# Reordered projection fills in the mixing rounds, attention output moved one slot later, and store semaphores given a starting credit

A Trainium2 kernel in raw Bass, reviewed for correctness before it was run.

## The reference

~~~python
import jax, jax.numpy as jnp
from jax import lax
import numpy as np
D_MODEL = 1024
BATCH = 1
SEQ = 1024
DEPTH = 1
HEAD_DIM = 64
N_HEADS_DIL = 8
N_HEADS_SB = 8
DIL_WIDTH = N_HEADS_DIL * HEAD_DIM
SB_WIDTH = N_HEADS_SB * HEAD_DIM
DIL_PATTERNS = ((128, 1), (512, 4), (2048, 16))
BLOCK = 128
ROPE_THETA = 500000.0
ROPE_DIM = HEAD_DIM // 4
N_MEM = 256
N_HEADS_MEM = 4
MEM_HEAD_DIM = 128
MEM_WIDTH = N_HEADS_MEM * MEM_HEAD_DIM
D_FF = -(-(8 * D_MODEL) // (3 * 256)) * 256
IN_COLS = 3 * DIL_WIDTH + 3 * SB_WIDTH + 2 * D_MODEL
RMS_EPS = 1e-6
MAX_POS_OFFSET = 1024
kernel_name = "hybrid_dilated_stickbreak_gated_block"
def _rmsnorm(x, g):
    xf = x.astype(jnp.float32)
    y = xf * lax.rsqrt(jnp.mean(xf * xf, axis=-1, keepdims=True) + RMS_EPS)
    return (y * g.astype(jnp.float32)).astype(x.dtype)
def _partial_rope(x, positions):
    half = ROPE_DIM // 2
    inv_freq = ROPE_THETA ** (-jnp.arange(half, dtype=jnp.float32) / half)
    ang = positions.astype(jnp.float32)[:, None, :, None] * inv_freq
    cos, sin = jnp.cos(ang), jnp.sin(ang)
    xf = x.astype(jnp.float32)
    x1, x2 = xf[..., :half], xf[..., half:ROPE_DIM]
    out = jnp.concatenate([x1 * cos - x2 * sin, x2 * cos + x1 * sin, xf[..., ROPE_DIM:]], axis=-1)
    return out.astype(x.dtype)
def _dilated_pattern(q, k, v, window, dilation):
    B, H, S, hd = q.shape
    L = S // dilation
    n_back = window // dilation
    C = BLOCK
    nb = -(-L // C)
    Lp = nb * C
    def to_stream(t):
        t = t.reshape(B, H, L, dilation, hd).transpose(0, 1, 3, 2, 4)
        t = jnp.pad(t, ((0, 0), (0, 0), (0, 0), (0, Lp - L), (0, 0)))
        return t.reshape(B, H, dilation, nb, C, hd)
    def with_prev(t):
        prev = jnp.pad(t, ((0, 0), (0, 0), (0, 0), (1, 0), (0, 0), (0, 0)))[:, :, :, :-1]
        return jnp.concatenate([prev, t], axis=4)
    qs = to_stream(q)
    kb = with_prev(to_stream(k))
    vb = with_prev(to_stream(v)).astype(jnp.float32)
    s = jnp.einsum('bhrnqd,bhrnkd->bhrnqk', qs, kb,
                   preferred_element_type=jnp.float32) * (hd ** -0.5)
    i = jnp.arange(C)[:, None]
    j = jnp.arange(2 * C)[None, :]
    dist = C + i - j
    band = (dist >= 0) & (dist <= n_back)
    in_cur = j >= C
    blk = jnp.arange(nb)[:, None, None]
    valid = band[None] & ((blk > 0) | in_cur[None])
    s = jnp.where(valid, s, -jnp.inf)
    m = jnp.max(s, axis=-1, keepdims=True)
    p = jnp.exp(s - m)
    den = jnp.sum(p, axis=-1)
    o = jnp.einsum('bhrnqk,bhrnkd->bhrnqd', p, vb) / den[..., None]
    lse = m[..., 0] + jnp.log(den)
    def from_stream(t):
        rest = t.shape[5:]
        t = t.reshape((B, H, dilation, Lp) + rest)[:, :, :, :L]
        t = jnp.moveaxis(t, 2, 3)
        return t.reshape((B, H, S) + rest)
    return from_stream(o), from_stream(lse)
def _dilated_attention(q, k, v):
    outs, lses = [], []
    for window, dilation in DIL_PATTERNS:
        o, lse = _dilated_pattern(q, k, v, window, dilation)
        outs.append(o)
        lses.append(lse)
    alpha = jax.nn.softmax(jnp.stack(lses, axis=0), axis=0)
    return jnp.einsum('gbhs,gbhsd->bhsd', alpha, jnp.stack(outs, axis=0))
def _stick_breaking(q, k, v):
    B, H, S, hd = q.shape
    nb = S // BLOCK
    qb = q.reshape(B, H, nb, BLOCK, hd).transpose(2, 0, 1, 3, 4)
    vf = v.astype(jnp.float32)
    kpos = jnp.arange(S)
    def block(args):
        qi, bi = args
        z = jnp.einsum('bhqd,bhkd->bhqk', qi, k,
                       preferred_element_type=jnp.float32) * (hd ** -0.5)
        qpos = bi * BLOCK + jnp.arange(BLOCK)
        strict = kpos[None, :] < qpos[:, None]
        log1m = jnp.where(strict, jax.nn.log_sigmoid(-z), 0.0)
        between = lax.cumsum(log1m, axis=3, reverse=True) - log1m
        a = jnp.where(strict, jnp.exp(jax.nn.log_sigmoid(z) + between), 0.0)
        return jnp.einsum('bhqk,bhkd->bhqd', a, vf)
    o = lax.map(block, (qb, jnp.arange(nb)))
    return o.transpose(1, 2, 0, 3, 4).reshape(B, H, S, hd)
def _memory_attention(hn, mem_n, w_q, w_kv, w_o):
    B, S, _ = hn.shape
    q = (hn @ w_q).reshape(B, S, N_HEADS_MEM, MEM_HEAD_DIM)
    kv = mem_n @ w_kv
    k = kv[..., :MEM_WIDTH].reshape(B, N_MEM, N_HEADS_MEM, MEM_HEAD_DIM)
    v = kv[..., MEM_WIDTH:].reshape(B, N_MEM, N_HEADS_MEM, MEM_HEAD_DIM)
    s = jnp.einsum('bshd,bmhd->bhsm', q, k,
                   preferred_element_type=jnp.float32) * (MEM_HEAD_DIM ** -0.5)
    p = jax.nn.softmax(s, axis=-1)
    o = jnp.einsum('bhsm,bmhd->bshd', p, v.astype(jnp.float32))
    return o.reshape(B, S, MEM_WIDTH).astype(hn.dtype) @ w_o
def _swiglu(n, w_gate, w_up, w_down):
    return (jax.nn.silu(n @ w_gate) * (n @ w_up)) @ w_down
def setup_inputs(seed: int = 0) -> dict:
    key = jax.random.key(seed)
    ks = jax.random.split(key, 20)
    def w(k, shape):
        return jax.random.normal(k, shape, jnp.float32) * (shape[-2] ** -0.5)
    def gain(k, shape):
        return 1.0 + 0.01 * jax.random.normal(k, shape, jnp.float32)
    x = jax.random.normal(ks[0], (BATCH, SEQ, D_MODEL), jnp.float32)
    mem = jax.random.normal(ks[1], (BATCH, N_MEM, D_MODEL), jnp.float32)
    offs = jax.random.randint(ks[2], (BATCH, 1), 0, MAX_POS_OFFSET, dtype=jnp.int32)
    positions = offs + jnp.arange(SEQ, dtype=jnp.int32)[None, :]
    return {
        "x": x,
        "mem": mem,
        "positions": positions,
        "g_mix": gain(ks[3], (DEPTH, D_MODEL)),
        "w_in": w(ks[4], (DEPTH, D_MODEL, IN_COLS)),
        "w_up_a": w(ks[5], (DEPTH, DIL_WIDTH, D_MODEL)),
        "w_up_b": w(ks[6], (DEPTH, SB_WIDTH, D_MODEL)),
        "w_out": w(ks[7], (DEPTH, D_MODEL, D_MODEL)),
        "g_mem_q": gain(ks[8], (DEPTH, D_MODEL)),
        "g_mem_kv": gain(ks[9], (DEPTH, D_MODEL)),
        "w_q_mem": w(ks[10], (DEPTH, D_MODEL, MEM_WIDTH)),
        "w_kv_mem": w(ks[11], (DEPTH, D_MODEL, 2 * MEM_WIDTH)),
        "w_o_mem": w(ks[12], (DEPTH, MEM_WIDTH, D_MODEL)),
        "g_ffn": gain(ks[13], (DEPTH, D_MODEL)),
        "w_ffn_gate": w(ks[14], (DEPTH, D_MODEL, D_FF)),
        "w_ffn_up": w(ks[15], (DEPTH, D_MODEL, D_FF)),
        "w_ffn_down": w(ks[16], (DEPTH, D_FF, D_MODEL)),
        "g_final": gain(ks[17], (D_MODEL,)),
    }
def reference(x, mem, positions, g_mix, w_in, w_up_a, w_up_b, w_out, g_mem_q, g_mem_kv,
              w_q_mem, w_kv_mem, w_o_mem, g_ffn, w_ffn_gate, w_ffn_up, w_ffn_down, g_final):
    B, S, _ = x.shape
    split_at = list(np.cumsum([DIL_WIDTH, DIL_WIDTH, DIL_WIDTH,
                               SB_WIDTH, SB_WIDTH, SB_WIDTH, D_MODEL]))
    def heads(t, nh):
        return t.reshape(B, S, nh, HEAD_DIM).transpose(0, 2, 1, 3)
    def merge(t):
        return t.transpose(0, 2, 1, 3).reshape(B, S, -1).astype(x.dtype)
    h = x
    for l in range(DEPTH):
        n = _rmsnorm(h, g_mix[l])
        proj = n @ w_in[l]
        qa, ka, va, qb, kb, vb, gate_a, gate_b = jnp.split(proj, split_at, axis=-1)
        qa = _partial_rope(heads(qa, N_HEADS_DIL), positions)
        ka = _partial_rope(heads(ka, N_HEADS_DIL), positions)
        o_a = merge(_dilated_attention(qa, ka, heads(va, N_HEADS_DIL)))
        o_b = merge(_stick_breaking(heads(qb, N_HEADS_SB), heads(kb, N_HEADS_SB),
                                    heads(vb, N_HEADS_SB)))
        mixed = (jax.nn.sigmoid(gate_a) * (o_a @ w_up_a[l])
                 + jax.nn.sigmoid(gate_b) * (o_b @ w_up_b[l]))
        h = h + mixed @ w_out[l]
        h = h + _memory_attention(_rmsnorm(h, g_mem_q[l]), _rmsnorm(mem, g_mem_kv[l]),
                                  w_q_mem[l], w_kv_mem[l], w_o_mem[l])
        h = h + _swiglu(_rmsnorm(h, g_ffn[l]), w_ffn_gate[l], w_ffn_up[l], w_ffn_down[l])
    return _rmsnorm(h, g_final)
_drawn_inputs = setup_inputs
def setup_inputs(seed=0):
    import zlib
    import numpy as np
    out = dict(_drawn_inputs(seed))
    spreads = {}
    factors = {'g_mix': 8.0, 'g_mem_q': 8.0, 'g_mem_kv': 8.0, 'g_ffn': 7.79, 'g_final': 5.751}
    for name, (base, spread) in spreads.items():
        noise = np.random.default_rng([zlib.crc32(name.encode()), seed]).standard_normal(out[name].shape)
        drawn = base * np.exp(spread * noise) if base else spread * noise
        out[name] = __import__('jax').numpy.asarray(drawn.astype(out[name].dtype))
    for name, factor in factors.items():
        out[name] = (out[name] * factor).astype(out[name].dtype)
    return out
~~~

## The kernel before

This version passed the check below.

Parts that the change does not touch are left out, as marked.

~~~python
from contextlib import ExitStack
import concourse.bass as bass
from concourse import mybir
ALU = mybir.AluOpType
ACT = mybir.ActivationFunctionType
F32 = mybir.dt.float32
F32R = mybir.dt.float32r
I32 = mybir.dt.int32
AX_X = mybir.AxisListType.X
P = 128
T = 1024
D = 1024
KT = D // P
HALF = 512
NB = T // P
HD = 64
PAIRS = 4
NM = 256
MH = 4
FF = 2816
FPAIRS = FF // P // 2
EPS = 1e-6
TINY = -1.0e30
NEG_MAX = -3.0e38
TILES_IN = 10
N_TILES = PAIRS * TILES_IN + KT + KT + MH + 2 * MH + KT // 2 + 6 * FPAIRS
G_MIX, G_MEMQ, G_MEMKV, G_FFN, G_FINAL = (KT * n for n in range(5))
UNITS = 32
ORDER = [(h, (b if h == 0 else NB - 1 - b)) for b in range(NB) for h in range(2)]
LAG = 3
SLOTS = UNITS + 4
class Plan:
    def __init__(self, names, passes, transposes):
        self.names = names
        self.units = {n: 2 * k for k, n in enumerate(names)}
        self.tile = {n: k for k, n in enumerate(m for m in names if m[0] != "T")}
        self.fill = [[] for _ in range(SLOTS)]
        self.end = {}
        todo = [(n, half, p) for n in names for half in range(2) for p in (range(3) if n[0] != "T" else (None,))]
        t_slots = list(transposes)
        for s in range(SLOTS):
            left = passes[s]
            while todo and (left or todo[0][2] is None):
                n, half, p = todo[0]
                if p is None:
                    if t_slots[0] > s:
                        break
                    t_slots.pop(0)
                else:
                    left -= 1
                self.fill[s].append(todo.pop(0))
                if p in (2, None):
                    self.end[(n, half)] = s
        assert not todo and not t_slots
        self.after = {"dve": [[] for _ in range(SLOTS + 3)], "act": [[] for _ in range(SLOTS + 3)]}
        def then(engine, slot, *what):
            self.after[engine][slot].append(what)
        for (n, half), s in self.end.items():
            if n[0] == "T":
                then("act", s + 1, "v_hi", n, half)
                then("dve", s + 1, "v_lo", n, half)
            else:
                then("dve", s + 1, "read", n, half)
        for n in names:
            s = self.end[(n, 1)]
            if n in ("KB", "QB"):
                then("act", s + 2, "hi", n)
                then("dve", s + 3, "lo", n)
            elif n in ("QA", "KA"):
                then("act", s + 2, "swap", n)
                then("dve", s + 3, "rope", n)
                then("act", s + 4, "hi", n)
                then("dve", s + 5, "lo", n)
            elif n[0] == "G":
                then("act", min(s + 2, SLOTS), "store", n)
ROUND = Plan(("KB", "QB", "VB", "G0", "TB", "G1", "QA", "KA", "VA", "G2", "TA", "G3"),
             [2] * 10 + [1] * 4 + [0] + [1] * 4 + [2] * 13 + [0] + [2] * 3, (13, 15, 31, 33))
LAST = Plan(("KB", "QB", "VB", "TB", "G0", "G1", "G2", "G3"),
            [1] * 12 + [2] * 3 + [0] * 3 + [2] * 6 + [1] * 12, (16, 16))
RAW = {"QA": 0, "KA": 1, "VA": 2, "KB": 0, "QB": 1, "VB": 2, "G0": 0, "G1": 1, "G2": 0, "G3": 1}
SPLIT_NUMBER = {"KB": 3, "QB": 4, "QA": 5, "KA": 6, "TB": 3, "TA": 5}
HEAD_UNITS = 8
HEAD_TILES = 3
def blk(n, size=P):
    return slice(n * size, (n + 1) * size)
def build(nc, xT, memT, positions, gains, weights, ident_d, rope_d, bias_d, mask_d, outT):
    with ExitStack() as ctx:
        gates_d = nc.dram_tensor("gates_scratch", [2 * KT, P, T], F32, kind="Internal").ap()
        o_d = nc.dram_tensor("o_scratch", [KT, P, T], F32, kind="Internal").ap()
        def sem(name):
            return ctx.enter_context(nc.semaphore(name))
        def keep(name, shape, dt):
            return ctx.enter_context(nc.sbuf_tensor(name, shape, dt))
        stage = keep("w_stage", [P, 2, KT * P], F32)
        w_hi = keep("w_hi", [P, 2, KT * P], F32R)
        w_lo = keep("w_lo", [P, 2, KT * P], F32R)
        n_hi = keep("n_hi", [P, KT, T], F32R)
        n_lo = keep("n_lo", [P, KT, T], F32R)
        rms = keep("rms", [P, T], F32)
        ident = keep("ident", [P, P], F32)
        mean_w = keep("mean_w", [P, P], F32)
        gain = keep("gain", [P, 5 * KT], F32)
        eps_col = keep("eps_col", [P, 1], F32)
        rope_c = keep("rope_c", [P, 2], F32)
        stat = keep("stat", [P, 4, 4], F32)
        def phase(*tensors):
            with ExitStack() as p:
                return [p.enter_context(nc.sbuf_tensor(n, s, d)) for n, s, d in tensors]
# ... lines 109 to 113 left out
        (sin_t, cos_t, qkA_q_hi, qkA_q_lo, qkA_k_hi, qkA_k_lo, qkB_q_hi, qkB_q_lo, qkB_k_hi,
         qkB_k_lo, vA, vB, pt_hi, pt_lo, rows, e_row, r_row, raw, swap, bias_A, mask_B,
         o_low, o_sum) = phase(
            ("sin_m", [P, T], F32), ("cos_m", [P, T], F32),
            *[(f"qk{n}", [P, T], F32R) for n in range(8)],
            ("vA", [P, NB, 2, 2, HD], F32R), ("vB", [P, NB, 2, 2, HD], F32R),
            ("pt_hi", [P, T], F32R), ("pt_lo", [P, T], F32R),
            ("rows", [P, 4, T], F32), ("e_row", [P, 2, T], F32), ("r_row", [P, T], F32),
            ("raw", [P, 3, T], F32), ("swap", [P, T], F32),
            ("bias_A", [P, T], F32), ("mask_B", [P, P], F32),
            ("o_low", [HD, 2, P], F32), ("o_sum", [HD, 2, P], F32))
        qk = {"A": (qkA_q_hi, qkA_q_lo, qkA_k_hi, qkA_k_lo), "B": (qkB_q_hi, qkB_q_lo, qkB_k_hi, qkB_k_lo)}
        v_of = {"A": vA, "B": vB}
# ... lines 127 to 143 left out
        ps = ctx.enter_context(nc.psum_tensor("ps", [P, 8, HALF], F32))
# ... lines 145 to 157 left out
        qk_hi_s, qk_lo_s, vt_hi_s = sem("qk_hi"), sem("qk_lo"), sem("vt_hi")
        gate_out = [sem("gate_out0"), sem("gate_out1")]
        logits_full, logits_free = sem("logits_full"), sem("logits_free")
        max_ready, exp_ready, pA_ready, pB_ready = sem("max_ready"), sem("exp_ready"), sem("pA_ready"), sem("pB_ready")
        abs_ready, soft_ready, arg_ready = sem("abs_ready"), sem("soft_ready"), sem("arg_ready")
        pt_full, pt_hi_s, pt_lo_s, av_full = sem("pt_full"), sem("pt_hi_s"), sem("pt_lo_s"), sem("av_full")
        o_low_s, o_sum_s, o_out = sem("o_low_s"), sem("o_sum_s"), [sem("o_out0"), sem("o_out1")]
        o_in, o_hi_s, o_lo_s = [sem("o_in0"), sem("o_in1")], sem("o_hi_s"), sem("o_lo_s")
        g_in, g_ready = [sem("g_in0"), sem("g_in1")], sem("g_ready")
# ... lines 167 to 178 left out
        B_MIX = 2
        B_ROUND = B_MIX + HEAD_UNITS
        BANKS_ROUND = 2 * len(ROUND.names)
        B_GATED = B_ROUND + (PAIRS - 1) * BANKS_ROUND + 2 * len(LAST.names)
        B_OUT = B_GATED + 4 * KT
        B_QM = B_OUT + 2 * KT
        B_KV = B_QM + 2 * MH
        B_OM = B_KV + 2 * MH
        B_FF = B_OM + 2 * KT
        B_FF_LOOP = B_FF + 8
        B_END = B_FF_LOOP + 24 * (FPAIRS - 1)
        W_GATED = PAIRS * TILES_IN
        W_OUT = W_GATED + KT
        W_QM = W_OUT + KT
        W_KV = W_QM + MH
        W_OM = W_KV + 2 * MH
        W_FF = W_OM + KT // 2
        W_FF_LOOP = W_FF + 4
        W_END = W_FF_LOOP + 6 * (FPAIRS - 1)
# ... lines 198 to 233 left out
        def _(pe):
            def passes(bank, units, mv_hi, mv_lo, which, ks, first, last):
                n = 0
                total = len(which) * len(ks)
                for p in which:
                    w = w_lo if p == 2 else w_hi
                    mv = mv_lo if p == 1 else mv_hi
                    for k in ks:
                        b, c = units(k)
                        ins = pe.matmul(bank, w[:, b, c:c + P], mv(k), start=(first and n == 0),
                                        stop=(last and n == total - 1))
                        if n == 0:
                            lead = ins
# ... lines 247 to 265 left out
            def unit_pass(tile_number, buffer, half, p, banks_read):
# ... lines 267 to 270 left out
                lead, last = product(ps[:, half, :], buffer, half, (p,))
                if p == 0 and half == 0:
                    lead.then_inc(w_begun, 1)
                if p == 2:
                    last.then_inc(bank_full, 1)
            def v_transposes(first_bank, unit, half, v_read):
                pe.wait_ge(bank_free, first_bank + (unit - 1))
                pe.wait_ge(bank_free, v_read)
                for n in range(4):
                    ins = pe.transpose(ps[:, half, blk(n)], raw[:, 2, blk(half * 4 + n)], ident[:])
                ins.then_inc(bank_full, 1)
            def round_(i, plan):
                base = i * UNITS
                bank = i * BANKS_ROUND + B_ROUND
                def logits(u):
# ... lines 286 to 302 left out
                def transposes(u):
                    if u < 16:
                        pe.wait_ge(pA_ready, i * 16 + (u + 1))
                    else:
                        pe.wait_ge(pB_ready, i * 16 + (u - 15))
                    if u:
                        pe.wait_ge(pt_lo_s, base + u)
                    for kb in range(ORDER[u % 16][1] + 1):
                        ins = pe.transpose(ps_t[:, blk(kb)], rows[:, u % 4, blk(kb)], ident[:])
                    ins.then_inc(pt_full, 1)
                def attend(u):
                    hd, qb = ORDER[u % 16]
                    v = v_of["AB"[u // 16]]
                    if u == 0:
                        pe.wait_ge(bank_free, bank)
                    if u == 16:
                        pe.wait_ge(bank_free, bank + (plan.units["TB"] + 2))
                    pe.wait_ge(pt_lo_s, base + (u + 1))
                    if u >= 2:
                        pe.wait_ge(o_sum_s, base + (u - 1))
                    n = 0
                    for kb in range(qb + 1):
                        for part in (pt_hi, pt_lo):
                            ins = pe.matmul(ps[:, 6 + u % 2, 0:P], v[:, kb, hd, :, :].rearrange("p a d -> p (a d)"),
                                            part[:, blk(kb)], start=(n == 0), stop=(n == 2 * qb + 1))
                            n += 1
                    ins.then_inc(av_full, 1)
                for s in range(SLOTS):
                    if s < UNITS:
                        logits(s)
                    if 0 <= s - LAG < UNITS:
                        transposes(s - LAG)
                    for name, half, p in plan.fill[s]:
                        unit = plan.units[name] + half
                        if p is None:
                            v_transposes(bank, unit, half, bank + (plan.units["V" + name[1]] + 2))
                        else:
                            tile = HEAD_TILES + plan.tile[name]
                            unit_pass(i * TILES_IN + (tile + 1), tile % 2, half, p, bank + (unit - 1))
                    if 0 <= s - LAG < UNITS:
                        attend(s - LAG)
            for tile in range(3):
                for half in range(2):
                    for p in range(3):
                        unit_pass(tile + 1, tile % 2, half, p, B_MIX + max(0, 2 * tile + half - 1))
            for half in range(2):
                v_transposes(B_MIX, 6 + half, half, B_MIX + 6)
            with pe.Fori(0, PAIRS - 1) as i:
                round_(i, ROUND)
            round_(PAIRS - 1, LAST)
            pe.wait_ge(o_lo_s, KT)
            pe.wait_ge(bank_free, B_GATED)
            with pe.Fori(0, KT // 2) as i:
                for b in range(2):
                    begin_tile(i * 2 + (W_GATED + b + 1))
                    for c in range(4):
                        half, m = c // 2, c % 2
                        n = 4 * b + c
                        pe.wait_ge(bank_free, i * 8 + (B_GATED + n - 3))
                        lead, last = passes(
                            ps[:, n % 4, :], lambda k: (b, k * P), lambda k: n_hi[:, k, blk(half, HALF)],
                            lambda k: n_lo[:, k, blk(half, HALF)], (0, 1, 2), range(4 * m, 4 * m + 4), True, True)
                        if c == 0:
                            lead.then_inc(w_begun, 1)
                        last.then_inc(bank_full, 1)
            pe.wait_ge(m_lo_s, 2 * KT)
            with pe.Fori(0, KT // 2) as i:
                for b in range(2):
                    begin_tile(i * 2 + (W_OUT + b + 1))
                    for half in range(2):
                        n = 2 * b + half
# ... lines 374 to 396 left out
            for t in range(2 * MH):
# ... lines 398 to 403 left out
                else:
                    for mt in range(2):
                        n = 0
                        for a, w in ((mg_hi, w_hi), (mg_lo, w_hi), (mg_hi, w_lo)):
                            for k in range(KT):
                                last = pe.matmul(bank[:, blk(mt)], a[:, k, blk(mt)], w[:, t % 2, blk(k)],
                                                 start=(n == 0), stop=(n == 3 * KT - 1))
                                if mt == 0 and n == 0:
                                    lead = last
                                n += 1
# ... lines 414 to 418 left out
            MU = MH * NB
# ... lines 420 to 470 left out
            def down(tile, buffer, start, ring_at):
                for n in range(KT):
# ... lines 473 to 475 left out
                    for half in range(2):
                        c = 2 * n + half
                        pe.wait_ge(bank_free, start + (c - 3))
                        lead, last = passes(
# ... lines 480 to 482 left out
                            (0, 1, 2), range(2), True, True)
                        if n % 4 == 0 and half == 0:
                            lead.then_inc(w_begun, 1)
                        last.then_inc(bank_full, 1)
# ... lines 487 to 505 left out
        def _(act):
# ... lines 507 to 531 left out
            act.activation(sin_t[:], rnd[:, 0, :], ACT.Sin).then_inc(sin_ready, 1)
            act.wait_ge(ang_ready, 2)
            act.activation(cos_t[:], rnd[:, 1, :], ACT.Sin).then_inc(sin_ready, 1)
            act.wait_ge(sin_ready, 2)
            act.dma_start(bias_A[:], bias_d).then_inc(bias_in, 16)
            act.dma_start(mask_B[:], mask_d).then_inc(bias_in, 16)
            act.preload_act_table_set("natural_log_exp_and_others")
            def swap_dma(n, src):
                for head in (0, HD):
                    for to, of in ((0, 8), (8, 0)):
                        act.dma_start(swap[head + to:head + to + 8, :], raw[head + of:head + of + 8, src, :]
                                      ).then_inc(swap_in[n], 16)
            def round_hi(name):
                m, which = name[1], name[0]
                act.activation(qk[m][0 if which == "Q" else 2][:], raw[:, RAW[name], :], ACT.Copy).then_inc(qk_hi_s, 1)
            def v_hi(m, half, bank_filled):
                act.wait_ge(bank_full, bank_filled)
                act.activation(v_of[m][:, blk(half, 4), :, 0, :],
                               ps[:, half, :].rearrange("p (n h d) -> p n h d", n=4, h=2), ACT.Copy
                               ).then_inc(vt_hi_s, 1)
            for n, name in enumerate(("QA", "KA")):
                act.wait_ge(bank_free, B_MIX + 2 * n + 2)
                swap_dma(n, n)
                act.wait_ge(rope_done, n + 1)
                round_hi(name)
            for half in range(2):
                v_hi("A", half, B_MIX + 6 + half + 1)
            def round_(i, plan):
                base = i * UNITS
                bank = i * BANKS_ROUND + B_ROUND
                for s in range(SLOTS + 1):
                    u = s
                    if 16 <= u < UNITS:
                        width = (ORDER[u % 16][1] + 1) * P
                        act.wait_ge(logits_full, base + (u + 1))
                        act.activation(rows[:, u % 4, 0:width], ps_rows[:, 0:width], ACT.Copy, scale=HD ** -0.5
                                       ).then_inc(logits_free, 1)
                    u = s - LAG - 1
                    if 0 <= u < UNITS:
                        act.wait_ge(av_full, base + (u + 1))
                        if u >= 2:
                            act.wait_ge(o_sum_s, base + (u - 1))
                        act.activation(o_low[:, u % 2, :], ps[HD:P, 6 + u % 2, 0:P], ACT.Copy).then_inc(o_low_s, 1)
                    u = s - LAG
                    if 0 <= u < UNITS:
                        width = (ORDER[u % 16][1] + 1) * P
                        act.wait_ge(pt_full, base + (u + 1))
                        act.activation(pt_hi[:, 0:width], ps_t[:, 0:width], ACT.Copy).then_inc(pt_hi_s, 1)
                    u = s - 2
                    if 16 <= u < UNITS:
                        row = rows[:, u % 4, 0:(ORDER[u % 16][1] + 1) * P]
                        act.wait_ge(arg_ready, i * 16 + (u - 15))
                        act.activation(row, row, ACT.Exp).then_inc(pB_ready, 1)
                    u = s
                    if u < UNITS:
                        width = (ORDER[u % 16][1] + 1) * P
                        if u < 16:
                            row = rows[:, u % 4, 0:width]
                            c = u % 4
                            act.wait_ge(max_ready, i * 16 + (u + 1))
                            act.activation(row, row, ACT.Exp, scale=HD ** -0.5, bias=stat[:, 1, c:c + 1],
                                           accum_out=stat[:, 2, c:c + 1]).then_inc(exp_ready, 1)
                        else:
                            e = e_row[:, u % 2, 0:width]
                            act.wait_ge(abs_ready, i * 16 + (u - 15))
                            act.activation(e, e, ACT.Exp).then_inc(act_step, 1)
                            act.wait_ge(act_step, i * 16 + (STEPS_ACT + u - 15))
                            act.activation(e, e, ACT.Ln, bias=1.0).then_inc(soft_ready, 1)
                    for what, name, *rest in plan.after["act"][s]:
                        unit = plan.units[name]
                        if what == "v_hi":
                            v_hi(name[1], rest[0], bank + (unit + rest[0] + 1))
                        elif what == "swap":
                            act.wait_ge(bank_free, bank + (unit + 2))
                            swap_dma(RAW[name], RAW[name])
                        elif what == "hi":
                            if name[1] == "A":
                                act.wait_ge(rope_done, i * 2 + (3 + RAW[name]))
                            else:
                                act.wait_ge(bank_free, bank + (unit + 2))
                            round_hi(name)
                        elif what == "store":
                            m = int(name[1])
                            act.wait_ge(bank_free, bank + (unit + 2))
                            act.dma_start(gates_d[bass.ds(i * 4 + m, 1), :, :].rearrange("o p n -> p (o n)"),
                                          raw[:, RAW[name], :]).then_inc(gate_out[m % 2], 16)
                    u = s - LAG - 2
                    if 0 <= u < UNITS:
                        store_o(i, u)
            def store_o(i, u):
                hd, qb = ORDER[u % 16]
                act.wait_ge(o_sum_s, i * UNITS + (u + 1))
                dst = o_d[bass.ds(i + 4 * (u // 16), 1), hd * HD:(hd + 1) * HD, blk(qb)].rearrange("o p n -> p (o n)")
                act.dma_start(dst, o_sum[:, u % 2, :]).then_inc(o_out[u % 2], 16)
            STEPS_ACT = steps[0]
            with act.Fori(0, PAIRS - 1) as i:
                round_(i, ROUND)
            round_(PAIRS - 1, LAST)
            steps[0] += PAIRS * 16
            for b in range(2):
                act.wait_ge(o_out[b], PAIRS * UNITS // 2 * 16)
                act.wait_ge(gate_out[b], PAIRS * 2 * 16)
            act.wait_ge(o_sum_s, PAIRS * UNITS)
            act.wait_ge(bank_full, B_GATED)
            act.wait_ge(bank_free, B_GATED)
            def load_o(k):
                act.dma_start(o_stage[:, k % 2, :], o_d[k]).then_inc(o_in[k % 2], 16)
            def load_gates(j, b):
                for g, at in ((g_a, 0), (g_b, KT)):
                    act.dma_start(g[:, b, :], gates_d[bass.ds(j + at, 1), :, :].rearrange("o p n -> p (o n)")
                                  ).then_inc(g_in[b], 16)
            load_o(0)
            load_o(1)
            load_gates(0, 0)
            load_gates(1, 1)
            for k in range(KT):
                act.wait_ge(o_in[k % 2], 16 * (k // 2 + 1))
                act.activation(n_hi[:, k, :], o_stage[:, k % 2, :], ACT.Copy).then_inc(o_hi_s, 1)
                if 1 <= k < KT - 1:
                    act.wait_ge(o_lo_s, k)
                    load_o(k + 1)
            act.preload_act_table(ACT.Sigmoid)
            def gated(i, more):
                for b in range(2):
                    act.wait_ge(g_in[b], i * 32 + 32)
                    for g in (g_a, g_b):
                        act.activation(g[:, b, :], g[:, b, :], ACT.Sigmoid).then_inc(g_ready, 1)
                    for half in range(2):
                        act.wait_ge(y_ready, i * 4 + (2 * b + half + 1))
                        apart(act)
                        act.activation(m_hi[:, bass.ds(i * 2 + b, 1), blk(half, HALF)].rearrange("p o n -> p (o n)"),
                                       y_a[:, half, :], ACT.Copy).then_inc(m_hi_s, 1)
# ... lines 664 to 712 left out
            MU = MH * NB
# ... lines 714 to 755 left out
        def _(dve):
# ... lines 757 to 765 left out
                dve.tensor_scalar(rms[:], flat(ps[:, 6:8, :]), EPS, None, ALU.add).then_inc(rms_raw, 1)
            dve.memset(mean_w[:], 1.0 / D)
            step(dve.memset(rms[:], 0.0))
            dve.wait_ge(const_in, 48)
            for k in range(KT):
                dve.wait_ge(nhi_ready, k + 1)
                dve.scalar_tensor_tensor(n_lo[:, k, :], x_f[:, k, :], gain[:, G_MIX + k:G_MIX + k + 1],
                                         n_hi[:, k, :].bitcast(F32), ALU.mult, ALU.subtract).then_inc(nlo_ready, 1)
                dve.wait_ge(squared, k + 1)
                if k:
                    dve.wait_ge(summed, k)
                dve.tensor_tensor(rms[:], rms[:], sq0[:, k % 2, :], ALU.add).then_inc(summed, 1)
            dve.wait_ge(bank_full, 2)
            for half in range(2):
                dve.tensor_scalar(rms[:, blk(half, HALF)], ps[:, half, :], EPS, None, ALU.add).then_inc(bank_free, 1)
            dve.wait_ge(pos_in, 16)
            step(dve.tensor_copy(ang[:], pos_i[:]))
            step(dve.tensor_scalar(ang[:], ang[:], rope_c[:, 0:1], None, ALU.mult))
            big = 12582912.0
            step(dve.tensor_scalar(rnd[:, 0, :], ang[:], 0.15915494309189535, big, ALU.mult, ALU.add))
            step(dve.tensor_scalar(rnd[:, 0, :], rnd[:, 0, :], -big, None, ALU.add))
            for part in (6.28125, 0.0019350051879882812, 3.0199159819390456e-07):
                step(dve.scalar_tensor_tensor(ang[:], rnd[:, 0, :], -part, ang[:], ALU.mult, ALU.add))
            pi = 3.1415925
            step(dve.tensor_scalar(ang[:], ang[:], pi, -pi, ALU.min, ALU.max))
            step(dve.scalar_tensor_tensor(rnd[:, 1, :], ang[:], -1.0, ang[:], ALU.mult, ALU.max))
            dve.tensor_scalar(rnd[:, 0, :], ang[:], rope_c[:, 1:2], None, ALU.mult).then_inc(ang_ready, 1)
            dve.tensor_scalar(rnd[:, 1, :], rnd[:, 1, :], -1.0, pi / 2, ALU.mult, ALU.add).then_inc(ang_ready, 1)
            dve.wait_ge(sin_ready, 2)
            step(dve.memset(swap[:], 0.0))
            dve.wait_ge(bias_in, 32)
            dve.wait_ge(rms_ready, 1)
            def read_out(name, half, bank_unit):
                dve.wait_ge(bank_full, bank_unit + 1)
                dve.tensor_tensor(raw[:, RAW[name], blk(half, HALF)], ps[:, half, :], rms[:, blk(half, HALF)],
                                  ALU.mult).then_inc(bank_free, 1)
            def lo_part(name, number, filled):
                dst, hi = qk[name[1]][1 if name[0] == "Q" else 3], qk[name[1]][0 if name[0] == "Q" else 2]
                dve.wait_ge(bank_free, filled)
                dve.wait_ge(qk_hi_s, number)
                dve.tensor_tensor(dst[:], raw[:, RAW[name], :], hi[:].bitcast(F32), ALU.subtract).then_inc(qk_lo_s, 1)
            def rope(src, swapped, follow):
                dve.wait_ge(swap_in[src], swapped)
                follow(dve.tensor_tensor(swap[:], swap[:], sin_t[:], ALU.mult))
                follow(dve.tensor_tensor(raw[:, src, :], raw[:, src, :], cos_t[:], ALU.mult))
                dve.tensor_tensor(raw[:, src, :], raw[:, src, :], swap[:], ALU.add).then_inc(rope_done, 1)
            def v_lo(m, half, number):
                v = v_of[m]
                dve.wait_ge(vt_hi_s, number)
                dve.tensor_tensor(v[:, blk(half, 4), :, 1, :],
                                  ps[:, half, :].rearrange("p (n h d) -> p n h d", n=4, h=2),
                                  v[:, blk(half, 4), :, 0, :].bitcast(F32), ALU.subtract).then_inc(bank_free, 1)
            read_out("QA", 0, B_MIX)
            read_out("QA", 1, B_MIX + 1)
            read_out("KA", 0, B_MIX + 2)
            rope(0, 64, step)
            read_out("KA", 1, B_MIX + 3)
            lo_part("QA", 1, B_MIX + 2)
            read_out("VA", 0, B_MIX + 4)
            rope(1, 64, step)
            read_out("VA", 1, B_MIX + 5)
            lo_part("KA", 2, B_MIX + 4)
            for half in range(2):
                v_lo("A", half, half + 1)
            def round_(i, plan, links):
                base = i * UNITS
                bank = i * BANKS_ROUND + B_ROUND
                local = [0]
                def link(ins):
                    local[0] += 1
                    ins.then_inc(dve_step, 1)
                    dve.wait_ge(dve_step, i * LINKS + (steps[0] + local[0]))
                for s in range(SLOTS + 2):
                    u = s
                    if u < UNITS:
                        width = (ORDER[u % 16][1] + 1) * P
                        row = rows[:, u % 4, 0:width]
                        c = u % 4
                        if u < 16:
                            dve.wait_ge(logits_full, base + (u + 1))
                            apart(dve)
                            dve.tensor_tensor_reduce(
                                out=row, in0=ps_rows[:, 0:width], in1=bias_A[:, T - width:T], scale=1.0,
                                scalar=NEG_MAX, op0=ALU.add, op1=ALU.max, accum_out=stat[:, 0, c:c + 1]
                            ).then_inc(logits_free, 1)
                            dve.wait_ge(logits_free, base + (u + 1))
                            dve.tensor_scalar(stat[:, 1, c:c + 1], stat[:, 0, c:c + 1], -HD ** -0.5, None, ALU.mult
                                              ).then_inc(max_ready, 1)
                        else:
                            dve.wait_ge(logits_free, base + (u + 1))
                            link(dve.tensor_tensor(row[:, width - P:width], row[:, width - P:width], mask_B[:], ALU.add))
                            dve.scalar_tensor_tensor(e_row[:, u % 2, 0:width], row, -1.0, row, ALU.mult, ALU.min
                                                     ).then_inc(abs_ready, 1)
                    u = s - LAG - 1
                    if 0 <= u < UNITS:
                        dve.wait_ge(o_low_s, base + (u + 1))
                        if u >= 2:
                            dve.wait_ge(o_out[u % 2], i * (UNITS // 2 * 16) + (u // 2) * 16)
                        dve.tensor_tensor(o_sum[:, u % 2, :], ps[0:HD, 6 + u % 2, 0:P], o_low[:, u % 2, :],
                                          ALU.add).then_inc(o_sum_s, 1)
                    u = s - LAG
                    if 0 <= u < UNITS:
                        width = (ORDER[u % 16][1] + 1) * P
                        dve.wait_ge(pt_hi_s, base + (u + 1))
                        dve.tensor_tensor(pt_lo[:, 0:width], ps_t[:, 0:width], pt_hi[:, 0:width].bitcast(F32),
                                          ALU.subtract).then_inc(pt_lo_s, 1)
                    u = s - 1
                    if 0 <= u < 16:
                        width = (ORDER[u % 16][1] + 1) * P
                        c = u % 4
                        dve.wait_ge(exp_ready, i * 16 + (u + 1))
                        link(dve.reciprocal(stat[:, 3, c:c + 1], stat[:, 2, c:c + 1]))
                        row = rows[:, u % 4, 0:width]
                        dve.tensor_scalar(row, row, stat[:, 3, c:c + 1], None, ALU.mult).then_inc(pA_ready, 1)
                    if 16 <= u < UNITS:
                        width = (ORDER[u % 16][1] + 1) * P
                        row, c_row, e = rows[:, u % 4, 0:width], r_row[:, 0:width], e_row[:, u % 2, 0:width]
                        if u > 16:
                            dve.wait_ge(arg_ready, i * 16 + (u - 16))
                        link(dve.tensor_scalar(c_row, row, 0.0, None, ALU.max))
                        dve.wait_ge(soft_ready, i * 16 + (u - 15))
                        link(dve.tensor_tensor_scan(c_row[:, ::-1], c_row[:, ::-1], e[:, ::-1], 0.0, ALU.add, ALU.add))
                        dve.tensor_tensor(row, row, c_row, ALU.subtract).then_inc(arg_ready, 1)
                    for what, name, *rest in plan.after["dve"][s]:
                        unit = plan.units[name]
                        if what == "v_lo":
                            v_lo(name[1], rest[0], i * 4 + (SPLIT_NUMBER[name] + rest[0]))
                        elif what == "rope":
                            rope(RAW[name], i * 64 + 128, link)
                        elif what == "lo":
                            lo_part(name, i * 4 + SPLIT_NUMBER[name], bank + (unit + 2))
                        elif what == "read":
                            if rest[0] == 0 and name in (("QA", "KA") if plan is ROUND else ("G2", "G3")):
                                dve.wait_ge(gate_out[RAW[name]], i * 32 + 16)
                            read_out(name, rest[0], bank + (unit + rest[0]))
                assert local[0] == links
                for b in range(2):
                    dve.wait_ge(gate_out[b], i * 32 + 32)
                    dve.wait_ge(o_out[b], i * (UNITS // 2 * 16) + UNITS // 2 * 16)
            LINKS = 16 + 3 * 16 + 4
            with dve.Fori(0, PAIRS - 1) as i:
                round_(i, ROUND, LINKS)
            round_(PAIRS - 1, LAST, LINKS - 4)
            steps[0] += PAIRS * LINKS - 4
            for k in range(KT):
                dve.wait_ge(o_hi_s, k + 1)
                dve.tensor_tensor(n_lo[:, k, :], o_stage[:, k % 2, :], n_hi[:, k, :].bitcast(F32), ALU.subtract
                                  ).then_inc(o_lo_s, 1)
            def column(t, j):
                return t[:, j, :] if isinstance(j, int) else flat(t[:, bass.ds(j, 1), :])
            GATED_LINKS = 4
            with dve.Fori(0, KT // 2) as i:
                for b in range(2):
                    j = i * 2 + b
                    for half in range(2):
                        n = 4 * b + 2 * half
                        ya, yb = y_a[:, half, :], y_b[:, half, :]
                        count = i * 4 + (2 * b + half + 1)
                        if half == 0:
                            dve.wait_ge(g_ready, i * 4 + (2 * b + 2))
                        dve.wait_ge(bank_full, i * 8 + (B_GATED + n + 1))
                        dve.tensor_tensor(ya, ps[:, n % 4, :], g_a[:, b, blk(half, HALF)], ALU.mult).then_inc(bank_free, 1)
                        dve.wait_ge(bank_full, i * 8 + (B_GATED + n + 2))
                        dve.tensor_tensor(yb, ps[:, (n + 1) % 4, :], g_b[:, b, blk(half, HALF)], ALU.mult).then_inc(bank_free, 1)
                        dve.wait_ge(bank_free, i * 8 + (B_GATED + n + 2))
                        dve.tensor_tensor(ya, ya, yb, ALU.add).then_inc(y_ready, 1)
                        dve.wait_ge(m_hi_s, count)
                        hi = flat(m_hi[:, bass.ds(j, 1), blk(half, HALF)])
                        lo = flat(m_lo[:, bass.ds(j, 1), blk(half, HALF)])
# ... lines 935 to 989 left out
            MU = MH * NB
# ... lines 991 to 1062 left out
def weight_stream(np, w_in, w_up_a, w_up_b, w_out, w_q_mem, w_kv_mem, w_o_mem, w_ffn_gate, w_ffn_up, w_ffn_down):
    w = tiles(w_in, P)
    out = []
    place = {"QA": 0, "KA": 4, "VA": 8, "QB": 12, "KB": 16, "VB": 20}
    out += [w[place[n]] for n in ("QA", "KA", "VA")]
    for i in range(PAIRS):
        for n in (ROUND if i < PAIRS - 1 else LAST).names:
            if n[0] == "G":
                out.append(w[24 + 4 * i + int(n[1])])
# ... lines 1072 to 1102 left out
def kernel(**inputs):
# ... lines 1104 to 1106 left out
    a = {n: np.asarray(v) for n, v in inputs.items()}
    layer = {n: a[n][0] for n in a if n.startswith(("w_", "g_")) and n != "g_final"}
    gains = [layer["g_mix"], layer["g_mem_q"], layer["g_mem_kv"], layer["g_ffn"], a["g_final"]]
    ident, rope, bias, mask = constants(np)
# ... lines 1111 to 1120 left out
    args = [nc.dram_tensor(f"{n}_in", v.shape, mybir.dt.from_np(v.dtype), kind="ExternalInput").ap()
            for n, v in arrays.items()]
    out = nc.dram_tensor("out_t", (KT, P, T), F32, kind="ExternalOutput").ap()
# ... lines 1124 to 1127 left out
~~~

## The change

The change aims to keep the tensor engine from stalling in the four mixing rounds. The value product of each unit (`attend`) runs one slot later, ahead of the next unit's transposes, so the split of the transposed probabilities has a full slot to finish. The ROUND plan moves VA and its transposes earlier, leaving QA and KA after them. `o_out` and `gate_out` start with a credit of 16, so the vector engine can wait for each buffer where it is reused instead of draining all stores at the end of every round.

~~~diff
--- before.py
+++ after.py
@@ -72,10 +72,10 @@
                 then("act", s + 4, "hi", n)
                 then("dve", s + 5, "lo", n)
             elif n[0] == "G":
                 then("act", min(s + 2, SLOTS), "store", n)
-ROUND = Plan(("KB", "QB", "VB", "G0", "TB", "G1", "QA", "KA", "VA", "G2", "TA", "G3"),
-             [2] * 10 + [1] * 4 + [0] + [1] * 4 + [2] * 13 + [0] + [2] * 3, (13, 15, 31, 33))
+ROUND = Plan(("KB", "QB", "VB", "G0", "TB", "VA", "G1", "TA", "QA", "KA", "G2", "G3"),
+             [2] * 10 + [1] * 4 + [0] + [1] * 4 + [2] * 4 + [0] + [2] * 12, (13, 15, 22, 24))
 LAST = Plan(("KB", "QB", "VB", "TB", "G0", "G1", "G2", "G3"),
             [1] * 12 + [2] * 3 + [0] * 3 + [2] * 6 + [1] * 12, (16, 16))
 RAW = {"QA": 0, "KA": 1, "VA": 2, "KB": 0, "QB": 1, "VB": 2, "G0": 0, "G1": 1, "G2": 0, "G3": 1}
 SPLIT_NUMBER = {"KB": 3, "QB": 4, "QA": 5, "KA": 6, "TB": 3, "TA": 5}
@@ -329,8 +329,10 @@
                     ins.then_inc(av_full, 1)
                 for s in range(SLOTS):
                     if s < UNITS:
                         logits(s)
+                    if 0 <= s - LAG - 1 < UNITS:
+                        attend(s - LAG - 1)
                     if 0 <= s - LAG < UNITS:
                         transposes(s - LAG)
                     for name, half, p in plan.fill[s]:
                         unit = plan.units[name] + half
@@ -338,10 +340,8 @@
                             v_transposes(bank, unit, half, bank + (plan.units["V" + name[1]] + 2))
                         else:
                             tile = HEAD_TILES + plan.tile[name]
                             unit_pass(i * TILES_IN + (tile + 1), tile % 2, half, p, bank + (unit - 1))
-                    if 0 <= s - LAG < UNITS:
-                        attend(s - LAG)
             for tile in range(3):
                 for half in range(2):
                     for p in range(3):
                         unit_pass(tile + 1, tile % 2, half, p, B_MIX + max(0, 2 * tile + half - 1))
@@ -558,16 +558,16 @@
                 v_hi("A", half, B_MIX + 6 + half + 1)
             def round_(i, plan):
                 base = i * UNITS
                 bank = i * BANKS_ROUND + B_ROUND
-                for s in range(SLOTS + 1):
+                for s in range(SLOTS + 2):
                     u = s
                     if 16 <= u < UNITS:
                         width = (ORDER[u % 16][1] + 1) * P
                         act.wait_ge(logits_full, base + (u + 1))
                         act.activation(rows[:, u % 4, 0:width], ps_rows[:, 0:width], ACT.Copy, scale=HD ** -0.5
                                        ).then_inc(logits_free, 1)
-                    u = s - LAG - 1
+                    u = s - LAG - 2
                     if 0 <= u < UNITS:
                         act.wait_ge(av_full, base + (u + 1))
                         if u >= 2:
                             act.wait_ge(o_sum_s, base + (u - 1))
@@ -614,11 +614,12 @@
                             m = int(name[1])
                             act.wait_ge(bank_free, bank + (unit + 2))
                             act.dma_start(gates_d[bass.ds(i * 4 + m, 1), :, :].rearrange("o p n -> p (o n)"),
                                           raw[:, RAW[name], :]).then_inc(gate_out[m % 2], 16)
-                    u = s - LAG - 2
+                    u = s - LAG - 3
                     if 0 <= u < UNITS:
                         store_o(i, u)
+                store_o(i, UNITS - 1)
             def store_o(i, u):
                 hd, qb = ORDER[u % 16]
                 act.wait_ge(o_sum_s, i * UNITS + (u + 1))
                 dst = o_d[bass.ds(i + 4 * (u // 16), 1), hd * HD:(hd + 1) * HD, blk(qb)].rearrange("o p n -> p (o n)")
@@ -628,10 +629,10 @@
                 round_(i, ROUND)
             round_(PAIRS - 1, LAST)
             steps[0] += PAIRS * 16
             for b in range(2):
-                act.wait_ge(o_out[b], PAIRS * UNITS // 2 * 16)
-                act.wait_ge(gate_out[b], PAIRS * 2 * 16)
+                act.wait_ge(o_out[b], PAIRS * UNITS // 2 * 16 + 16)
+                act.wait_ge(gate_out[b], PAIRS * 2 * 16 + 16)
             act.wait_ge(o_sum_s, PAIRS * UNITS)
             act.wait_ge(bank_full, B_GATED)
             act.wait_ge(bank_free, B_GATED)
             def load_o(k):
@@ -792,8 +793,11 @@
             dve.tensor_scalar(rnd[:, 0, :], ang[:], rope_c[:, 1:2], None, ALU.mult).then_inc(ang_ready, 1)
             dve.tensor_scalar(rnd[:, 1, :], rnd[:, 1, :], -1.0, pi / 2, ALU.mult, ALU.add).then_inc(ang_ready, 1)
             dve.wait_ge(sin_ready, 2)
             step(dve.memset(swap[:], 0.0))
+            for b in range(2):
+                dve.memset(o_sum[:, b, :], 0.0).then_inc(o_out[b], 16)
+                dve.memset(raw[:, b, 0:1], 0.0).then_inc(gate_out[b], 16)
             dve.wait_ge(bias_in, 32)
             dve.wait_ge(rms_ready, 1)
             def read_out(name, half, bank_unit):
                 dve.wait_ge(bank_full, bank_unit + 1)
@@ -855,13 +859,12 @@
                             dve.wait_ge(logits_free, base + (u + 1))
                             link(dve.tensor_tensor(row[:, width - P:width], row[:, width - P:width], mask_B[:], ALU.add))
                             dve.scalar_tensor_tensor(e_row[:, u % 2, 0:width], row, -1.0, row, ALU.mult, ALU.min
                                                      ).then_inc(abs_ready, 1)
-                    u = s - LAG - 1
+                    u = s - LAG - 2
                     if 0 <= u < UNITS:
                         dve.wait_ge(o_low_s, base + (u + 1))
-                        if u >= 2:
-                            dve.wait_ge(o_out[u % 2], i * (UNITS // 2 * 16) + (u // 2) * 16)
+                        dve.wait_ge(o_out[u % 2], i * (UNITS // 2 * 16) + (u // 2 + 1) * 16)
                         dve.tensor_tensor(o_sum[:, u % 2, :], ps[0:HD, 6 + u % 2, 0:P], o_low[:, u % 2, :],
                                           ALU.add).then_inc(o_sum_s, 1)
                     u = s - LAG
                     if 0 <= u < UNITS:
@@ -894,15 +897,14 @@
                             rope(RAW[name], i * 64 + 128, link)
                         elif what == "lo":
                             lo_part(name, i * 4 + SPLIT_NUMBER[name], bank + (unit + 2))
                         elif what == "read":
+                            if rest[0] == 0 and name in ("KB", "QB"):
+                                dve.wait_ge(gate_out[RAW[name]], i * 32 + 16)
                             if rest[0] == 0 and name in (("QA", "KA") if plan is ROUND else ("G2", "G3")):
-                                dve.wait_ge(gate_out[RAW[name]], i * 32 + 16)
+                                dve.wait_ge(gate_out[RAW[name]], i * 32 + 32)
                             read_out(name, rest[0], bank + (unit + rest[0]))
                 assert local[0] == links
-                for b in range(2):
-                    dve.wait_ge(gate_out[b], i * 32 + 32)
-                    dve.wait_ge(o_out[b], i * (UNITS // 2 * 16) + UNITS // 2 * 16)
             LINKS = 16 + 3 * 16 + 4
             with dve.Fori(0, PAIRS - 1) as i:
                 round_(i, ROUND, LINKS)
             round_(PAIRS - 1, LAST, LINKS - 4)
~~~

## The check

The check is the build for the chip, then a run in the instruction-level simulator with its race detector on. The run must end, and the outputs must be finite and agree with the reference within bounds. The ways it can end:

A. it passes
B. a data race: two accesses to the same memory (SBUF, PSUM or DRAM) that nothing orders, a PSUM bank conflict among them
C. a semaphore race: a wait that different increments can meet, or an increment or clear that is not ordered with a wait and can change what the wait sees
D. deadlock or hang: instructions wait on each other for ever, whether the build finds the cycle, the simulator stops, or the run times out
E. NaN or inf turns up in an output or on the way
F. wrong values: finite, but they differ from the reference by more than the check allows
G. a read of memory that was never written or still holds another tile's data, or an access out of bounds
H. the build refuses the kernel: no space, an operand or instruction that the hardware rules do not allow, or a check of the builder such as low-precision accumulation
I. the chip stops the program with an error

## The review, before the run

**Fill plan.** The new passes cover 36 slots and sum to 60, which is ten tiles of six. The ends are KB 1/2, QB 4/5, VB 7/8, G0 10/13, TB 13/15, VA 17/19, G1 21/22, TA 22/24, QA 25/26, KA 28/29, G2 31/32 and G3 34/35. DVE reads and `v_lo` follow in unit order, including the shared slots 14 and 23, so `bank_free` counts keep their meaning. `SPLIT_NUMBER` still matches the order KB, QB, QA, KA and TB, TA. Link counts are unchanged.

**vA overwritten earlier.** `v_hi("A")` runs at slot 23 after `bank_full` of TA. The last A unit is attended in PE slot 19, ahead of TA in PE order. Safe.

**pt_hi and pt_lo.** `attend(u-1)` now precedes `transposes(u)` in the same slot, so `pt_full` for u implies that the old contents were read. Safe.

**PSUM banks 6 and 7 across rounds.** `o_sum(31)` is at DVE slot 36, ahead of the G3 half 1 read there. `attend(0)` of the next round waits for that `bank_free`. Safe.

**Deadlock.** TA0 in PE slot 22 waits for the G1 half 0 read in DVE slot 22, and QA half 1 in slot 25 waits for TA1's `v_lo`. Both fills come after that slot's logits and transposes, so no cycle closes.

**raw.** KB and QB wait for `i * 32 + 16`; QA and KA wait for `i * 32 + 32`. With the credit these are the right stores. The KA `lo` (slot 34) and the G3 read (slot 35) are close, with only DVE order between a read and a write. The new `memset` of `raw` is likewise ordered with the head's QA read only by the engine.

**Credit.** The memsets add 16 before any store can be issued, because the stores depend on later DVE work. A compute increment of 16 on a DMA semaphore is unusual; the Trainium skill's DMA page asks that such a semaphore be 0 at first DMA use. The arithmetic itself is consistent.

**Output stores: the least trusted place.** The ACT loop is now `for s in range(SLOTS + 2)`, so s reaches 37. `u = s - LAG - 3` gives 37 - 6 = 31, so the loop already stores unit 31. The added `store_o(i, UNITS - 1)` after the loop stores it again. `o_sum_s` is already high enough, so both DMAs go out back to back. They write the same block of `o_d` from `o_sum[:, 1, :]`, with no wait on `o_out[1]` between them. The skill's DMA page says that sharing a queue does not order two DMAs, so this is an unordered write after write in DRAM at the end of round 0.

The counts also drift. Each round adds 17 × 16 = 272 to `o_out[1]`, where the waits assume 256. After round 0 it holds 16 + 272 = 288.

- In round 1, u = 1 waits for 256 + 16 = 272. The first 16 stores can meet that while the duplicate still reads `o_sum[:, 1, :]`, which DVE then overwrites. Either of the two DMAs can also supply the last increments.
- u = 3 waits for 288, which is met without unit 1's store of that round, so `o_sum[:, 1, :]` may be rewritten under that DMA.
- The final ACT wait is 1024 + 16 = 1040 against a true total of 16 + 4 × 272 = 1104, so `load_o` may begin before the last stores land.

`o_out[0]` has no such error. The duplicate carries identical bytes, so values could come out right in a benign timing; the race detector is what should object. The DRAM overlap comes first in time. The ambiguous semaphore wait follows in round 1, which makes a semaphore report the main alternative.

**Numerics.** No arithmetic changes.

A 0.14, B 0.55, C 0.20, D 0.03, E 0.01, F 0.02, G 0.01, H 0.03, I 0.01.

Forecast: B.

## The result

The version failed with a data race.

~~~text
RaceCondition: Single-core race (core 0)
WRITE(raw) without proper synchronization with prior op WRITE(raw) which is DVE instruction #34, but this WRITE is only synchronized with DVE instructions through #32.
Prior Instruction I-6960 : DVE Memset out=[dt.float32@raw_set:[[3072, 128], [1, 1]]] mode=Const constant=0  update:S[gate_out0]+=16
Current Instruction I-6966 : DVE TensorTensor wait:S[bank_full]>=3 out=[dt.float32@raw_set:[[3072, 128], [1, 512]]] in=[dt.float32@ps_set:[[4096, 128], [1, 512]], dt.float32@rms_set:[[1024, 128], [1, 512]]] op=AluOpType.mult  update:S[bank_free]++1
~~~

## The repair

A later version passed the same check. Against the failing version:

~~~diff
--- before.py
+++ after.py
@@ -612,19 +612,18 @@
                             round_hi(name)
                         elif what == "store":
                             m = int(name[1])
                             act.wait_ge(bank_free, bank + (unit + 2))
                             act.dma_start(gates_d[bass.ds(i * 4 + m, 1), :, :].rearrange("o p n -> p (o n)"),
                                           raw[:, RAW[name], :]).then_inc(gate_out[m % 2], 16)
                     u = s - LAG - 3
                     if 0 <= u < UNITS:
                         store_o(i, u)
-                store_o(i, UNITS - 1)
             def store_o(i, u):
                 hd, qb = ORDER[u % 16]
                 act.wait_ge(o_sum_s, i * UNITS + (u + 1))
                 dst = o_d[bass.ds(i + 4 * (u // 16), 1), hd * HD:(hd + 1) * HD, blk(qb)].rearrange("o p n -> p (o n)")
                 act.dma_start(dst, o_sum[:, u % 2, :]).then_inc(o_out[u % 2], 16)
             STEPS_ACT = steps[0]
             with act.Fori(0, PAIRS - 1) as i:
                 round_(i, ROUND)
             round_(PAIRS - 1, LAST)
@@ -791,18 +790,20 @@
             step(dve.tensor_scalar(ang[:], ang[:], pi, -pi, ALU.min, ALU.max))
             step(dve.scalar_tensor_tensor(rnd[:, 1, :], ang[:], -1.0, ang[:], ALU.mult, ALU.max))
             dve.tensor_scalar(rnd[:, 0, :], ang[:], rope_c[:, 1:2], None, ALU.mult).then_inc(ang_ready, 1)
             dve.tensor_scalar(rnd[:, 1, :], rnd[:, 1, :], -1.0, pi / 2, ALU.mult, ALU.add).then_inc(ang_ready, 1)
             dve.wait_ge(sin_ready, 2)
             step(dve.memset(swap[:], 0.0))
             for b in range(2):
                 dve.memset(o_sum[:, b, :], 0.0).then_inc(o_out[b], 16)
                 dve.memset(raw[:, b, 0:1], 0.0).then_inc(gate_out[b], 16)
+            for b in range(2):
+                dve.wait_ge(gate_out[b], 16)
             dve.wait_ge(bias_in, 32)
             dve.wait_ge(rms_ready, 1)
             def read_out(name, half, bank_unit):
                 dve.wait_ge(bank_full, bank_unit + 1)
                 dve.tensor_tensor(raw[:, RAW[name], blk(half, HALF)], ps[:, half, :], rms[:, blk(half, HALF)],
                                   ALU.mult).then_inc(bank_free, 1)
             def lo_part(name, number, filled):
                 dst, hi = qk[name[1]][1 if name[0] == "Q" else 3], qk[name[1]][0 if name[0] == "Q" else 2]
                 dve.wait_ge(bank_free, filled)
@@ -892,18 +893,21 @@
                     for what, name, *rest in plan.after["dve"][s]:
                         unit = plan.units[name]
                         if what == "v_lo":
                             v_lo(name[1], rest[0], i * 4 + (SPLIT_NUMBER[name] + rest[0]))
                         elif what == "rope":
                             rope(RAW[name], i * 64 + 128, link)
                         elif what == "lo":
                             lo_part(name, i * 4 + SPLIT_NUMBER[name], bank + (unit + 2))
                         elif what == "read":
+                            if rest[0] == 0 and name[0] == "G" and (plan is ROUND or name in ("G0", "G1")):
+                                split_of = {"G0": "KB", "G1": "QB", "G2": "QA", "G3": "KA"}[name]
+                                dve.wait_ge(qk_lo_s, i * 4 + SPLIT_NUMBER[split_of])
                             if rest[0] == 0 and name in ("KB", "QB"):
                                 dve.wait_ge(gate_out[RAW[name]], i * 32 + 16)
                             if rest[0] == 0 and name in (("QA", "KA") if plan is ROUND else ("G2", "G3")):
                                 dve.wait_ge(gate_out[RAW[name]], i * 32 + 32)
                             read_out(name, rest[0], bank + (unit + rest[0]))
                 assert local[0] == links
             LINKS = 16 + 3 * 16 + 4
             with dve.Fori(0, PAIRS - 1) as i:
                 round_(i, ROUND, LINKS)
~~~

## Which parts matter

Each of these was run through the same check:

- only the part of the repair at lines 621 to 621 (from `store_o(i, UNITS - 1)`) of the failing version: failed with a data race, as before
- only the part of the repair at lines 800 to 800 (from `dve.wait_ge(bias_in, 32)`) of the failing version: failed with a data race ("RaceCondition: Single-core race (core 0) / WRITE(raw) without proper synchronization with prior op READ(raw) which is DVE instruction #306, but this WRITE is only synchronized with DVE instructions through #303. / Prior Instruction I-7872 : DVE TensorTensor wait:S[qk_hi]>=R[DVE_tmp_7635] out=[dt.float32r@qk3_set:[[1024, 128], [1, 1024]]] in=[dt.float32@raw_set+1024:[[3072, 128], [1, 1024]], dt.float32@qk2_set:[[1024, 128], [1, 1024]]] op=AluOpType.subtract  update:S[qk_lo]++1")
- only the part of the repair at lines 901 to 901 (from `if rest[0] == 0 and name in ("KB", "QB"):`) of the failing version: failed with a data race, as before
- the repair without its part at lines 621 to 621 (from `store_o(i, UNITS - 1)`) of the failing version: failed with a data race ("RaceCondition: Single-core race (core 0) / WRITE(o_scratch) without proper synchronization with prior op WRITE(o_scratch) that updates o_out1 to 272, but this WRITE only waited on o_out1 >= 256. Both are SDMA packets (numbered per (queue, engine) ring, over the whole run, in the order their producers registered them): prior is packets on HWDGE queue of Activation (qActDynamicHW) engines 0,1,2,3,4,5,6,7,8,9,10,11,12,13,14,15 (#57 on engine 0); current is packets on HWDGE queue of Activation (qActDynamicHW) engines 0,1,2,3,4,5,6,7,8,9,10,11,12,13,14,15 (#5")
- the repair without its part at lines 800 to 800 (from `dve.wait_ge(bias_in, 32)`) of the failing version: failed with a data race, as before
- the repair without its part at lines 901 to 901 (from `if rest[0] == 0 and name in ("KB", "QB"):`) of the failing version: failed with a data race ("RaceCondition: Single-core race (core 0) / WRITE(raw) without proper synchronization with prior op READ(raw) which is DVE instruction #306, but this WRITE is only synchronized with DVE instructions through #303. / Prior Instruction I-7868 : DVE TensorTensor wait:S[qk_hi]>=R[DVE_tmp_7631] out=[dt.float32r@qk3_set:[[1024, 128], [1, 1024]]] in=[dt.float32@raw_set+1024:[[3072, 128], [1, 1024]], dt.float32@qk2_set:[[1024, 128], [1, 1024]]] op=AluOpType.subtract  update:S[qk_lo]++1")

## Why

The reported fault is in the new start credit. After `step(dve.memset(swap[:], 0.0))` the change issues four memsets on DVE. One of them is `dve.memset(raw[:, b, 0:1], 0.0).then_inc(gate_out[b], 16)`. The next DVE instruction that writes `raw[:, 0, ...]` is `read_out("QA", 0, B_MIX)`. Before it, DVE waits for `bias_in`, `rms_ready` and `bank_full` at `B_MIX + 1` = 3, the `wait:S[bank_full]>=3` of the message. None of these follows from the memset. Column 0 of all 128 partitions is therefore written twice, and no wait between the writes is fed by the first of them.

The numbers fit. If the stepped `swap` memset is DVE instruction #32, the `o_sum` memset for b = 0 is #33 and the `raw` memset is #34. DVE had waited through #32 only.

The credit is waited for too late. `o_sum` is first written under a wait for `o_out[u % 2]`, which is 16 for unit 0, so its memset is covered. For `raw`, the first wait on `gate_out` is at KB and QB inside the round. The head has by then written QA and KA into the same two slots.

The repair's `dve.wait_ge(gate_out[b], 16)` makes DVE wait for the memsets themselves. It cures the reported race: with that part alone the message changes, and without it the first message returns. The message names b = 0 only, and the runs do not settle whether the wait for b = 1 is needed.

Two further races lay behind it.

- **KA split against G3.** In the new ROUND plan KA ends at slot 29, so `lo_part` reads `raw[:, 1, :]` in DVE slot 34. G3 half 0 ends at 34 and overwrites that slot in DVE slot 35. The `link` waits of B units end at slot 32 (unit 31), so none falls between. In the old plan KA ended at 25 and its split ran in slot 30, with links after it. The tool names this split: `raw_set+1024`, `qk3_set` and `qk2_set` are KA's. The new wait on `qk_lo_s` orders the read before the write, and without it this race is reported. Whether the waits for G0, G1 and G2 are needed was not run separately.
- **Duplicate store.** The loop to s = 37 already stores unit 31, since 37 - 6 = 31, and `store_o(i, UNITS - 1)` stores it again. In round 0 the first of the two brings `o_out[1]` to 16 + 16 × 16 = 272. DVE had waited for (31 // 2 + 1) × 16 = 256 before writing `o_sum`. These are the two values in the message of the repair without its deletion. Removing the line also returns the total to 16 + 4 × 256 = 1040, the final ACT wait.

All three parts are needed to pass. Only the wait at line 800 concerns the message first reported.

## On a chip

Nothing shown establishes harm from the reported pair: two more DVE memsets and several waits stand between the two writes, and the Trainium skill's VectorE page measures stale same-engine read-after-write without a semaphore but gives no case of two writes. The duplicate store could do harm by the code's own counts, because in round 1 unit 1 may rewrite `o_sum[:, 1, :]` once `o_out[1]` reaches 272, while the duplicate may still be reading it; no chip run is shown. The repair keeps the starting credit, against the rule cited in the review that a DMA semaphore be 0 at first DMA use; the simulator run does not show that a chip accepts it.

## The review in hindsight

The letter was right, but for another pair than the one the tool reported. The review rested on the second store of unit 31, and its arithmetic there (17 stores a round, 288 after round 0, 1040 against 1104) agrees with the 272 and 256 in the later run's message. That fault was real but hidden behind two earlier ones. "The DRAM overlap comes first in time" compared it with the semaphore wait of round 1, and the run of the repair without its deletion bears that out; what it left out were the two pairs on `raw`.

The pair that failed first stands in the review: "The new `memset` of `raw` is likewise ordered with the head's QA read only by the engine." So does the race behind it: "The KA `lo` (slot 34) and the G3 read (slot 35) are close, with only DVE order between a read and a write." Both were noted and left without a verdict, as if program order on DVE were enough.

The code shows that it is not relied on. The line just above the new memsets is `step(dve.memset(swap[:], 0.0))`. `lo_part` waits for `bank_free`, which DVE itself raised, and the A units wait for `logits_free` before reading a statistic that DVE has just written. Asking which semaphore the QA read waits for that the memset feeds would have found none.

## What to carry to other kernels

When a semaphore is given a starting credit by a dummy write, find the first later writer of that buffer and check that it waits for the credit, not only the first user in the main loop. In this raw kernel, program order on DVE did not satisfy the race detector for a write after a write or a write after a read of the same bytes, so look for the wait that orders each such pair. When a schedule is reordered, list the pairs that used to be far apart and check which wait now falls between them. When a loop bound is extended to cover a tail, check that no call after the loop repeats the last item, and total the increments against the final wait.
